# A change to a kernel

A Trainium2 kernel in raw Bass. Each change is traced through the code before it is run; then its result is given, and at the end why.

## The inputs

From the reference program:

~~~python
D_MODEL = 1024
BATCH = 1
SEQ = 1024
DEPTH = 1
D_MIX = D_MODEL
HEAD_DIM = 64
N_Q_HEADS = 8
N_KV_HEADS = 2
Q_PER_KV = N_Q_HEADS // N_KV_HEADS
D_ATTN = N_Q_HEADS * HEAD_DIM
D_CONV = D_MIX - D_ATTN
CONV_WIDTH = 31
WINDOW = 128
BLOCK = 128
N_BUCKETS = 32
MAX_EXACT = N_BUCKETS // 2
MAX_DISTANCE = 128
D_FF = int(math.ceil(8 * D_MODEL / 3 / 256) * 256)
EPS = 1e-6
D_Q = N_Q_HEADS * HEAD_DIM
D_KV = N_KV_HEADS * HEAD_DIM
D_IN = D_Q + 2 * D_KV + 2 * D_CONV
CHUNK = 64
Q_BLOCK = 128
MEM_LEN = 256
MLA_HEADS = 4
MLA_Q_RANK = 256
MLA_KV_RANK = 128
MLA_NOPE = 64
MLA_ROPE = 32
MLA_V = 128
ROPE_THETA = 10000.0
FOX_HEADS = 4
FOX_DIM = 64
CHK_HEADS = 4
CHK_DIM = 64
CHK_LEFT = 8
BAND = (CHK_LEFT + 1) * CHUNK
REL_MAX = 128
REL_SIZE = (CHUNK - 1) + REL_MAX + 1
A_WIDTH = MLA_HEADS * MLA_V
B_WIDTH = FOX_HEADS * FOX_DIM
C_WIDTH = CHK_HEADS * CHK_DIM
MIX_WIDTH = A_WIDTH + B_WIDTH + C_WIDTH
IN_WIDTH = sum(IN_SIZES)
CROSS_HEADS = 4
CROSS_DIM = 128
def setup_inputs(seed=0):
    out = dict(first_inputs(seed))
    for name, value in second_inputs(seed + 1).items():
        if name != "x":
            out[name + "_2"] = value
    return out
def setup_inputs(seed=0):
    import zlib
    import numpy as np
    out = dict(_drawn_inputs(seed))
    spreads = {}
    factors = {'attn_sinks': 8.0,
     'q_norm_2': 6.653,
     'norm_cross_2': 8.0,
     'norm_mem_2': 8.0,
     'norm_ffn_2': 2.757}
    for name, (base, spread) in spreads.items():
        noise = np.random.default_rng([zlib.crc32(name.encode()), seed]).standard_normal(out[name].shape)
        drawn = base * np.exp(spread * noise) if base else spread * noise
        out[name] = jnp.asarray(drawn.astype(out[name].dtype))
    for name, factor in factors.items():
        out[name] = (out[name] * factor).astype(out[name].dtype)
    return out
~~~

## The kernel

This version passes the check below. Parts that the changes do not touch are left out, as marked.

~~~python
import math
from contextlib import ExitStack
import numpy as np
import concourse.bass as bass
from concourse import mybir
F32 = mybir.dt.float32
F32R = mybir.dt.float32r
ACT = mybir.ActivationFunctionType
ALU = mybir.AluOpType
AX = mybir.AxisListType
S = 1024
D = 1024
NT = 8
# ... lines 14 to 19 left out
KB = 1024
RT = D ** -0.5
RING = 5
# ... lines 23 to 41 left out
    def wait_ge(self, signal, key):
        if self.counting:
            return
        value = signal.at[key]
        if self.met.get(signal.sem.name, 0) < value:
            self.met[signal.sem.name] = value
            self.e.wait_ge(signal.sem, value)
# ... lines 49 to 83 left out
        src = w[:, c0:c0 + n].rearrange("(k p) c -> p k c", p=128)
# ... lines 85 to 158 left out
        src = I["w_uq_2"][0][k * 128:(k + 1) * 128, :].rearrange("p (h c) -> p h c", h=4)
# ... lines 160 to 188 left out
def build(nc, ctx, I, out_dram):
    BASE = 16512
    off = {"stage": BASE, "wh": BASE + 8 * KB, "wl": BASE + (8 + 4 * RING) * KB}
    off["ah"] = off["wl"] + 4 * RING * KB
    off["al"] = off["ah"] + 32 * KB
    off["extra"] = SCRATCH + 128
    off["sg"] = off["al"] + 32 * KB
    off["big"] = off["sg"] + 4 * KB
    off["small"] = off["big"] + 88 * KB
    def sb(name, shape, at, dt=F32):
        return nc.alloc_sbuf_tensor_at(name, shape, dt, offset=at)
    def big(name, shape, kb, dt=F32):
        return sb(name, shape, off["big"] + int(kb * KB), dt)
    P = ctx.enter_context(nc.psum_tensor("P", [128, 8, 512], F32))
    PF = P[:, :, :].rearrange("p b n -> p (b n)")
    stage = [sb(f"stage{i}", [128, 1024], off["stage"] + 4 * KB * i) for i in range(2)]
    WH = [sb(f"wh{i}", [128, 1024], off["wh"] + 4 * KB * i, F32R) for i in range(RING)]
    WL = [sb(f"wl{i}", [128, 1024], off["wl"] + 4 * KB * i, F32R) for i in range(RING)]
    WS = [sb(f"ws{i}", [128, 1024], off["wl"] + 4 * KB * i) for i in range(RING)]
    stage += [sb("stage2", [128, 1024], off["sg"]), big("stage3", [128, 1024], 72)]
    AH = sb("ah", [128, 8, 1024], off["ah"], F32R)
    AL = sb("al", [128, 8, 1024], off["al"], F32R)
    SG = [sb(f"sg{i}", [128, 512], off["sg"] + 2 * KB * i) for i in range(2)]
    at = off["small"]
    smalls = {}
    for name, n in (("ident", 128), ("nhalf", 8), ("epsc", 8), ("sinks", 8), ("nsink", 8), ("warm", 8), ("stats", 480),
                    ("ra", 64), ("causal", 128), ("fbias", 1)):
        smalls[name] = sb(name, [128, n], at)
# ... lines 217 to 220 left out
    PE, AC, DV, PL = Port(), Port(), Port(), Port()
# ... lines 222 to 228 left out
    wh, ah, cp, ex, sq, gl = (signal(AC, "act_" + n) for n in (
        "weight_hi", "rows_hi", "copies", "exps", "squares", "gates"))
    al, ev, xn, res, mx, sm, tap, zf, wd = (signal(DV, "dve_" + n) for n in (
        "rows_lo", "evacuated", "normed", "residual", "maxima", "small", "taps", "fills", "weight_lo"))
    wl, rs, ro, pz = (signal(PL, "pool_" + n) for n in ("weight_lo", "inverse_roots", "rope", "fills"))
# ... lines 234 to 237 left out
    l_const, l_misc, l_b1, l_b2, l_mem, l_kv, l_gout, l_nar, l_fb, l_rq, l_xkv = (landing("l_" + n) for n in (
        "const", "misc", "b1", "b2", "mem", "kv", "gout", "nar", "fb", "rq", "xkv"))
# ... lines 240 to 247 left out
    signals = [mm, tp, sc, pv, wh, ah, cp, ex, sq, gl, al, ev, xn, res, mx, sm, tap, zf, wd, wl, rs, ro, pz, ws, l_const,
               l_misc, l_b1, l_b2, l_mem, l_kv, l_gout, l_nar, l_fb, l_rq, l_xkv, *l_stage, *l_gb, *l_xr, *l_h,
               *l_x0, l_cw, l_last, *l_sk, *l_out, *l_ff, *l_raw, *l_t2, *l_xd, su]
    def after(port, stage_name):
        for other in engines:
            if stage_name in other.stage_end:
                port.wait_ge(*other.stage_end[stage_name])
# ... lines 255 to 311 left out
        for before in ring_before[user]:
# ... lines 313 to 323 left out
    def lows(n):
        return (wd if n in lows_by_dve else wl), n
# ... lines 326 to 334 left out
    def slot_free(port, n):
        before = slot_before[n]
        if before is not None:
            (name, i), (down_name, j) = in_sevens(before), in_downs(before)
            if name:
                port.wait_ge(*((wd, (name, (i // 2, "A22"))) if i < 4 else (wl, (name, (i // 2, "S4")))))
# ... lines 341 to 356 left out
    def send_to(c):
        e = AC.e
        while sent[0] < min(c + 1, len(plan)):
            n = sent[0]
            if in_sevens(n)[0] is None and in_downs(n)[0] is None:
                AC.wait_ge(l_stage[place(n)], n)
                ring_free(AC, (None, n))
                e.activation(WH[n % RING][:, 0:plan[n][0]], stage[place(n)][:, 0:plan[n][0]], ACT.Copy).then_inc(*wh.up(n))
            sent[0] += 1
    def low_half(port, n, sig):
        w = plan[n][0]
        port.wait_ge(wh, n)
        port.e.tensor_tensor(WL[n % RING][:, 0:w], stage[place(n)][:, 0:w], WH[n % RING][:, 0:w].bitcast(F32),
                             ALU.subtract).then_inc(*sig.up(n))
    def low_to(c):
        while lowered[0] < min(c + 1, len(plan)):
            n = lowered[0]
            if n not in lows_by_dve and in_sevens(n)[0] is None and in_downs(n)[0] is None:
                low_half(PL, n, wl)
# ... lines 376 to 467 left out
    XN = [big(f"xn{i}", [128, 1024], kb) for i, kb in enumerate((8, 12, 48, 52))]
    XP = [big(f"xp{i}", [128, 1024], kb) for i, kb in enumerate((16, 20, 32, 36))] + XN
    class Pass:
# ... lines 471 to 473 left out
        def __init__(self, name, number, old, g_post, g_pre, new, began):
            self.name, self.p, self.old, self.g_post, self.g_pre, self.new = name, number, old, g_post, g_pre, new
            self.began, self.xn, self.gb0 = began, XN, GB[0]
# ... lines 477 to 516 left out
        def xn_of(self, t):
            return self.xn[t % len(self.xn)]
        def junk_free(self, t):
            if t >= len(self.xn):
# ... lines 521 to 530 left out
        def residual_dve(self, t, free=()):
# ... lines 532 to 536 left out
            if t >= 2:
                DV.wait_ge(sq, (self.name, "h", t - 2))
                DV.wait_ge(xn, (self.name, t - 2))
# ... lines 540 to 572 left out
        def norm_dve(self, t):
            DV.wait_ge(rs, (self.name, "r2", t))
            DV.wait_ge(l_gb[1], self.name)
            DV.e.scalar_tensor_tensor(self.xn_of(t)[:, :], HT[t % 2][:, :], norm_cols(self.p, t)[7], GB[1][:, :], ALU.mult,
                                      ALU.mult).then_inc(*xn.up((self.name, t)))
        def turn_pe(self, t, banks):
            transposes(self.xn_of(t), 8, (self.name, t), banks, (xn, (self.name, t)))
# ... lines 580 to 583 left out
        def store(self, t):
            cs = slice(512 if t == 3 else 0, 1024)
            SP.wait_ge(xn, ("final", t))
            SP.e.dma_start(out_dram[128 * t:128 * t + 128, cs], XN[t % 4][:, cs]).then_inc(*l_out[t % 4].up(t))
    ALS = sb("als", [128, 8, 1024], off["al"])
# ... lines 589 to 600 left out
    class PairedPass(Pass):
        in_rows = 4
        def __init__(self, *a):
            super().__init__(*a)
            self.xn, self.gb0 = XP, GP
# ... lines 606 to 622 left out
        def turn(self, t, banks, freed):
# ... lines 624 to 626 left out
            PE.wait_ge(xn, (self.name, t))
# ... lines 628 to 786 left out
    def input_loads():
        e = SP.e
        def row(t):
            if t >= 6:
                SP.wait_ge(xn, ("x", t - 6))
# ... lines 792 to 830 left out
    def mixer1_loads():
# ... lines 832 to 834 left out
        after(SP, "u0")
# ... lines 836 to 848 left out
    def x_norm(t):
        DV.wait_ge(rs, ("x", t))
        DV.wait_ge(l_gb[1], "x")
        DV.e.scalar_tensor_tensor(n0[t % 4][:, :], x0[t % 6][:, :], norm_cols(1, t)[7], GB[1][:, :], ALU.mult,
                                  ALU.mult).then_inc(*xn.up(("x", t)))
    def x_turn_pe(t):
        transposes(n0[t % 4], 8, ("x", t), X_BANKS[t], (xn, ("x", t)))
# ... lines 856 to 958 left out
        src, dst = hp[:, c, w + a:w + b], acc[:, c, a:b]
# ... lines 960 to 975 left out
    def mixer1_act():
# ... lines 977 to 1020 left out
        def kv_copy(name, th):
            b = KVQ_BANKS[name][th]
            AC.wait_ge(mm, (name, 0, th))
            after(AC, "u0")
# ... lines 1025 to 1045 left out
    def mixer1_dve():
# ... lines 1047 to 1071 left out
        DV.wait_ge(xn, ("x", 5))
# ... lines 1073 to 1112 left out
    def mixer1_pool():
# ... lines 1114 to 1120 left out
        after(PL, "u0")
# ... lines 1122 to 1127 left out
    MH = sb("mh", [128, 8, 256], off["ah"] + 16 * KB, F32R)
    ML = sb("ml", [128, 8, 256], off["al"] + 16 * KB, F32R)
    mem_sq = sb("mem_sq", [128, 1024], off["ah"] + 16 * KB)
    memx = [sb(f"memx{i}", [128, 1024], off["ah"] + (24 + 4 * i) * KB) for i in range(2)]
    gmem = sb("gmem", [128, 1024], off["al"] + 24 * KB)
    xk_out = sb("xk_out", [128, 4, 256], off["al"] + 28 * KB)
    xv_out = sb("xv_out", [128, 2, 512], off["ah"] + 24 * KB)
# ... lines 1135 to 1141 left out
    def swa_steps():
        for i in range(N1 + 3):
# ... lines 1144 to 1151 left out
            for tb in conv_step(i):
                yield i, ("yc", tb)
# ... lines 1154 to 1169 left out
    def mem_loads():
        e = SP.e
        after(SP, "q3")
# ... lines 1173 to 1180 left out
    def swa_pe():
# ... lines 1182 to 1219 left out
        def conv_turn(tb):
            b = SWA_BANK["yc", tb]
            claim(b, cp, ("yc", tb))
# ... lines 1223 to 1226 left out
            ins.then_inc(*tp.up(("yc", tb)))
        def mem_turn(i, g):
            b = SWA_BANK["mem", i, g]
            claim(b, al, ("mem", i, g))
            PE.wait_ge(xn, ("mem", i))
# ... lines 1232 to 1283 left out
    def swa_act():
# ... lines 1285 to 1304 left out
        for i in range(N1 + 3):
# ... lines 1306 to 1313 left out
            for tb in conv_step(i):
                AC.wait_ge(tp, ("yc", tb))
                e.activation(yc1[tb][:, :], P[:, SWA_BANK["yc", tb], :], ACT.Copy).then_inc(*cp.up(("yc", tb)))
# ... lines 1317 to 1341 left out
    def swa_dve():
# ... lines 1343 to 1387 left out
        def conv_stat(tb):
            bs, mv = conv_cols(tb)[0:2]
            DV.wait_ge(cp, ("yc", tb))
            e.bn_stats(bs, yc1[tb][:, :]).then_inc(*sm.up(("bn", tb)))
            DV.wait_ge(sm, ("bn", tb))
            e.bn_aggr(mv, bs).then_inc(*sm.up(("mv", tb)))
        def conv_norm(tb):
            mv, r = conv_cols(tb)[1], conv_cols(tb)[3]
            DV.wait_ge(rs, ("yc", tb))
            e.tensor_scalar(yc1[tb][:, :], yc1[tb][:, :], mv[:, 0:1], r, ALU.subtract, ALU.mult).then_inc(
                *xn.up(("yc", tb)))
        for i in range(N1 + 3):
# ... lines 1400 to 1418 left out
            if i in (7, 8):
                k = i - 7
                DV.wait_ge(rs, ("mem", k))
                e.scalar_tensor_tensor(memx[k][:, :], memx[k][:, :], mem_cols(k)[2], gmem[:, :], ALU.mult,
                                       ALU.mult).then_inc(*xn.up(("mem", k)))
# ... lines 1424 to 1432 left out
    def swa_pool():
        for i in range(N1 + 3):
# ... lines 1435 to 1439 left out
            for tb in conv_step(i - 1):
                bs, mv, v, r = conv_cols(tb)
                inverse_rms(mv[:, 1:2], epsc[:, 0:1], v, r, ("yc", tb), (sm, ("mv", tb)))
# ... lines 1443 to 1449 left out
    def z_turn(th, c):
        b = LN_BANKS[th][c]
        claim(b, gl, ("z", th, c))
        for tb in range(4 * th, 4 * th + 4):
            PE.wait_ge(xn, ("yc", tb))
# ... lines 1455 to 1535 left out
    def out_began(port):
        after(port, "mixer1")
    def wo_began(port):
        after(port, "mla")
        stored(port, "ffn1")
    def co_began(port):
        after(port, "cross")
        stored(port, "wo")
    def down_began(name):
        def began(port):
            port.wait_ge(mm, (name, (NF - 1, "S4")))
            port.wait_ge(wl, (name, (NF - 1, "S4")))
# ... lines 1548 to 1552 left out
    class DownPass(Pass):
# ... lines 1554 to 1557 left out
        def previous(self, t, n=4):
            i = ORDER.index(t) - n
            return ORDER[i] if i >= 0 else None
        def old_rows(self, t):
            i = ORDER.index(t) % 4
# ... lines 1563 to 1641 left out
        def norm_dve(self, t):
            DV.wait_ge(rs, (self.name, "r2", t))
            DV.wait_ge(l_gb[1], self.name)
            DV.e.scalar_tensor_tensor(self.xn_of(t)[:, :], CR[t][:, :], norm_cols(self.p, t)[7], GB[1][:, :], ALU.mult,
                                      ALU.mult).then_inc(*xn.up((self.name, t)))
# ... lines 1647 to 1658 left out
        def last_norm_dve(self):
            DV.wait_ge(sm, ("last", 1))
            DV.wait_ge(rs, (self.name, "r2", 3))
            DV.e.tensor_scalar(XN[3][:, 512:1024], HT[1][:, 512:1024], norm_cols(self.p, 3)[7], None, ALU.mult).then_inc(
                *xn.up((self.name, 3)))
# ... lines 1664 to 1666 left out
    class LoadedPass(PairedPass):
        def early_loads(self):
            e = SP.e
            after(SP, "xq")
# ... lines 1671 to 1676 left out
        def start_loads(self):
            pass
# ... lines 1679 to 1702 left out
        def residual_dve(self, t, free=()):
            h, x = HT[t % 2], XR[t % 2]
            if t >= 2:
                DV.wait_ge(sq, (self.name, "h", t - 2))
                DV.wait_ge(xn, (self.name, t - 2))
# ... lines 1708 to 1720 left out
        def norm_dve(self, t):
# ... lines 1722 to 1725 left out
            DV.e.scalar_tensor_tensor(n[:, 512:1024], HT[t % 2][:, 512:1024], r, GB[1][:, 512:1024], ALU.mult,
                                      ALU.mult).then_inc(*xn.up((self.name, t)))
# ... lines 1728 to 1794 left out
    def wo_ready(j, p, t):
        k = WO_ORDERS[j][p]
        return [(al, (("mla" if k < 4 else "fox" if k < 6 else "chunk", t), 0))]
    def wo_order(j, p):
        return WO_ORDERS[j][p]
    def co_ready(j, p, t):
        return [(al, (("cross", t), 0))]
# ... lines 1802 to 1807 left out
    SB = big("sb", [128, 4, 512], 76)
# ... lines 1809 to 1814 left out
    ES = {u: sb(f"es{i}", [128, 512], off["extra"] + 2 * KB * i) for i, u in enumerate(EARLY_SUMS)}
    ES[2, "S2"] = ES[0, "S2"]
    class Ffn:
# ... lines 1818 to 1831 left out
        def lower_there(self, m, op):
            by_dve = op not in ("A11", "A12") if m < 2 else (m, op) in self.third_lows
            return wd if by_dve else wl, (self.name, (m, op))
# ... lines 1835 to 1962 left out
        def upper(self, u):
# ... lines 1964 to 1972 left out
            AC.e.activation(hi, src, ACT.Copy).then_inc(*wh.up((self.name, (m, op))))
# ... lines 1974 to 2103 left out
        def down_upper(self, u):
# ... lines 2105 to 2121 left out
            AC.e.activation(self.weight_place(u)[0], self.weight_whole(u), ACT.Copy).then_inc(
                *wh.up((self.name, "d", u)))
# ... lines 2124 to 2136 left out
        def lower_dve(self, m, op):
# ... lines 2138 to 2140 left out
            DV.wait_ge(wh, (self.name, (m, op)))
# ... lines 2142 to 2292 left out
        def down_lower(self, u):
# ... lines 2294 to 2299 left out
            DV.wait_ge(wh, (self.name, "d", u))
# ... lines 2301 to 2387 left out
        def lower(self, m, op):
# ... lines 2389 to 2391 left out
            PL.wait_ge(wh, (self.name, (m, op)))
            PL.e.tensor_tensor(lo, src, hi.bitcast(F32), ALU.subtract).then_inc(*wl.up((self.name, (m, op))))
# ... lines 2394 to 2476 left out
    class Heads:
# ... lines 2478 to 2480 left out
        biased = False
        paired_from = None
# ... lines 2483 to 2496 left out
        def paired(self, x):
            return self.paired_from is not None and x >= self.paired_from
        def steps(self):
            return self.n + (3 if self.paired_from is None else 6)
# ... lines 2501 to 2521 left out
                AC.wait_ge(tp, (self.kind, "pair", x - 4))
            AC.e.activation(self.pairs_out[x // 2 % 2][:, :], P[:, 6, 0:128], ACT.Copy).then_inc(
                *cp.up((self.kind, "pair", x)))
        def pair_turn_pe(self, x):
            i, h = self.at(x)
            if h == 1:
                claim(7, ev, (self.kind, "o", i))
            PE.wait_ge(cp, (self.kind, "pair", x))
            PE.e.transpose(P[:, 7, 64 * h - 64:64 * h + 64], self.pairs_out[x // 2 % 2][:, :], ident[:, :]).then_inc(
# ... lines 2531 to 2536 stand in the diff
            for it in range(self.steps()):
                if it < self.n:
                    i, h = self.at(it)
                    (W, size, _), a, p = self.view(it), self.width(i)[0], self.pairs[it % len(self.pairs)]
                    claim(p[0], freed, (self.kind, it))
                    if W > 512:
                        claim(p[1], freed, (self.kind, it))
                    self.inputs_ready(PE, it)
                    for w in range(0, W, size):
                        n = min(size, W - w)
                        keys = self.k(h, a + w, a + w + n)
                        for y, part in enumerate(keys):
                            ins = e.matmul(P[:, p[w // size], 0:n], self.q(h, i), part, start=y == 0,
                                           stop=y == len(keys) - 1)
                            if y == 0 and w + n == W and self.mask_on_pe(it):
                                e.matmul(P[:, p[w // size], n - 128:n], ident_r[:, :], causal_r[:, :], start=False,
# ... lines 2553 to 2560 stand in the diff
                    for g in range(0, nb, 4):
                        b, w = turn_bank((self.kind, x, g)), min(4, nb - g)
                        claim(b, ev if self.turns_by_dve(x, g) else cp, (self.kind, "pt", x, g))
                        PE.wait_ge(ex, (self.kind, x))
                        for j in range(w):
                            ins = e.transpose(P[:, b, 128 * j:128 * j + 128],
                                              self.probs[x % 3][:, 128 * (g + j):128 * (g + j) + 128], ident[:, :])
                        ins.then_inc(*tp.up((self.kind, x, g)))
                if it % 2 and self.paired(it - 4) and it - 4 < self.n:
# ... lines 2570 to 2572 left out
                if it >= 3 and not self.paired(it - 3):
# ... lines 2574 to 2580 left out
                    for kb in range(nb):
                        ins = e.matmul(P[:, b, self.dv * h:self.dv * h + self.dv], self.pt(x, kb, 1)[:, 0, :],
# ... lines 2583 to 2587 left out
            if self.paired_from is None:
                self.later_pe(self.steps() + 1)
            self.before_last_turn()
            if self.kind != "mla":
                self.last_turn_pe()
        def last_turn_pe(self):
            self.later_pe(self.steps() + (2 if self.paired_from is None else 1))
            PE.ends(self.kind)
        def before_last_turn(self):
            pass
        def filling_act(self, it):
            pass
# ... lines 2600 to 2617 left out
        def act(self):
            e = AC.e
            self.began(AC)
            for it in range(self.steps()):
# ... lines 2622 to 2628 left out
                if it < self.n:
# ... lines 2630 to 2632 left out
                    if self.biased:
                        AC.wait_ge(mx, (self.kind, it))
                    else:
                        AC.wait_ge(sm, (self.kind, "nm", it))
                    if it >= 3:
                        AC.wait_ge(*self.last_turn(it - 3))
                    e.activation(dst, dst if self.biased else src, ACT.Exp, bias=head_cols(it)[0],
                                 scale=-1.0 if self.biased else 1.0, accum_out=head_rows(i)[0][:, h:h + 1]).then_inc(*ex.up((self.kind, it)))
                if self.row_at(it, 6, 9) is not None:
                    self.square(self.row_at(it, 6, 9))
                if it in self.sends:
# ... lines 2644 to 2651 stand in the diff
            AC.wait_ge(ev, (self.kind, "o", i))
            if i >= 2:
                AC.wait_ge(rs, (self.kind, i - 2))
            AC.e.activation(self.junk(i), self.outs[i % len(self.outs)][:, :], ACT.Square, scale=n ** -0.5,
                            accum_out=s).then_inc(*sq.up((self.kind, i)))
        def dve(self):
            e = DV.e
            self.began(DV)
            for it in range(self.steps()):
                if 2 <= it <= self.n + 1 and not self.paired(it):
# ... lines 2662 to 2671 left out
                if i is not None:
                    rsum, rden = head_rows(i)
                    b, x = 7 if self.paired(4 * i) else 6 + i % 2, 4 * i + 3
                    DV.wait_ge(ex, (self.kind, x))
                    e.reciprocal(rden, rsum).then_inc(*sm.up((self.kind, "rden", i)))
                    DV.wait_ge(sm, (self.kind, "rden", i))
                    DV.wait_ge(*((tp, (self.kind, "pair", x)) if self.paired(x) else (pv, (self.kind, x))))
                    self.out_free(i)
                    e.tensor_tensor(self.outs[i % len(self.outs)][:, :].rearrange("p (h d) -> p h d", h=self.nh),
                                    P[:, b, 0:self.nh * self.dv].rearrange("p (h d) -> p h d", h=self.nh),
# ... lines 2682 to 2690 stand in the diff
        def turned_dve(self, it):
            pass
        def out_free(self, i):
            if i >= 2:
                DV.wait_ge(tp, ((self.kind, i - 2), 0))
        def maximum(self, x):
            W, _, src = self.view(x)
            DV.wait_ge(sc, (self.kind, x))
            self.mask(x, W, src)
            DV.e.tensor_reduce(head_cols(x)[0], src, AX.X, ALU.max, negate=True).then_inc(*sm.up((self.kind, "nm", x)))
# ... lines 2701 to 2705 left out
        def pool(self):
            for i in range(NT):
                self.roots(i)
            PL.ends(self.kind)
        def roots(self, i):
            s, v, r = group_cols(i)
            inverse_rms(s, epsc[:, 0:1], v, r, (self.kind, i), (sq, (self.kind, i)))
        def scaled(self, i, dst, g):
            DV.wait_ge(rs, (self.kind, i))
            DV.wait_ge(l_gout, "all")
            DV.e.scalar_tensor_tensor(dst, self.outs[i % len(self.outs)][:, :], group_cols(i)[2], g, ALU.mult,
                                      ALU.mult).then_inc(*xn.up((self.kind, i)))
# ... lines 2718 to 2723 left out
    yc = big("yc", [128, 8, 256], 62.5)
    gout = sb("gout", [128, 1024], off["sg"])
    fqs = big("fqs", [128, 4, 1024], 70.5, F32R)
    fk1 = big("fk1", [128, 4, 1024], 16, F32R)
    fk2 = [sb(f"fk2_{i}", [128, 1024], off["extra"] + 4 * KB * i, F32R) for i in range(3)] + [big("fk2_3", [128, 1024], 4, F32R)]
    fb = sb("fb", [128, 4, 1024], off["al"])
# ... lines 2730 to 2757 left out
    def chunk_sp():
        e = SP.e
        load_to(first["cv"] + 1)
        after(SP, "cq")
        stored(SP, "ffn1")
        e.dma_start(gout[:, :], I["out_norm_2"][0].partition_broadcast(128)).then_inc(*l_gout.up("all"))
# ... lines 2764 to 2779 left out
    def chunk_in_act():
        e = AC.e
        c = first["chunk"]
        def queries(m, th):
            AC.wait_ge(mm, ("cq", m, th))
            after(AC, "ffn1")
# ... lines 2786 to 2789 left out
        def keys(m, th):
            AC.wait_ge(mm, ("ck", m, th))
            after(AC, "cq")
# ... lines 2793 to 2819 left out
    def chunk_in_dve():
        e = DV.e
        def queries(m, th):
            DV.wait_ge(ah, ("cq", m, th))
            after(DV, "ffn1")
# ... lines 2825 to 2830 left out
        def keys(m, th):
            DV.wait_ge(ah, ("ck", m, th))
            after(DV, "cq")
# ... lines 2834 to 2857 left out
    class Chunked(Heads):
        kind, dv, biased = "chunk", 64, True
        probs = [big(f"s2_{i}", [128, 640], 50 + 2.5 * i) for i in range(3)]
        turned = [big(f"pt2_{i}", [128, 5, 128], 57.5 + 2.5 * i) for i in range(2)]
        outs = [big("o2", [128, 256], 86.5)]
# ... lines 2863 to 2880 left out
        def began(self, port):
            after(port, "chunk_in")
# ... lines 2883 to 2890 left out
        def junk(self, i):
            return yc[:, i, :]
        def out_free(self, i):
            if i >= 1:
                DV.wait_ge(xn, ("chunk", i - 1))
# ... lines 2896 to 2901 left out
        def later_act(self, it):
            pass
        def later_dve(self, it):
            if it >= 7 and it % 4 == 3:
                i = (it - 7) // 4
                self.scaled(i, yc[:, i, :], gout[:, 768:1024])
        def pool(self):
            for i in range(NT):
                if i < 2:
                    low_to(self.sends[3 + 3 * i])
                self.roots(i)
            PL.ends(self.kind)
    chunked = Chunked()
# ... lines 2915 to 2918 left out
    ident_r = sb("ident_r", [128, 128], off["extra"] + 14 * KB, F32R)
    causal_r = sb("causal_r", [128, 128], off["extra"] + 14 * KB + 512, F32R)
# ... lines 2921 to 2967 left out
    def narrow_sp():
        e = SP.e
        after(SP, "chunk")
# ... lines 2971 to 2987 left out
    def narrow_pe():
        def turn(t):
            b = narrow_turn_bank(t)
            claim(b, al, ("nar", t))
            PE.wait_ge(ev, ("nar", t))
# ... lines 2993 to 2995 left out
            ins.then_inc(*tp.up(("nar", t)))
# ... lines 2997 to 3007 left out
        token_group("nar", first["narrow"], 2, 420, narrow_bank, ev, "ffn1", lambda t: turn(t - 1) if t else None)
# ... lines 3009 to 3024 left out
    def narrow_act():
        e = AC.e
        after(AC, "chunk")
        def turned(t):
            b, cs = narrow_turn_bank(t), slice(128 * t, 128 * t + 128)
            AC.wait_ge(tp, ("nar", t))
            e.activation(CH[:, :, cs], P[:, b, 0:384].rearrange("p (k c) -> p k c", k=3), ACT.Copy).then_inc(
                *ah.up(("nar", t)))
            e.activation(kpe[64:96, cs], P[64:96, b, 384:512], ACT.Copy)
            e.activation(fl[0:4, cs], P[0:4, b, 384:512], ACT.Copy).then_inc(*cp.up(("nar", t)))
        for t in range(NT):
            b, T, s = narrow_bank(t), tt_ring[t % 2], narrow_cols(t)[0]
            AC.wait_ge(mm, ("nar", t))
            if t >= 2:
                AC.wait_ge(tp, ("nar", t - 2))
            e.activation(T[:, 0:256], P[:, b, 0:256], ACT.Square, accum_out=s[:, 0:1])
            e.activation(T[:, 256:384], P[:, b, 256:384], ACT.Square, accum_out=s[:, 1:2]).then_inc(*sq.up(("nar", t)))
# ... lines 3042 to 3066 left out
    def narrow_dve():
        e = DV.e
        after(DV, "chunk")
# ... lines 3070 to 3072 left out
        def turned(t):
            b, cs = narrow_turn_bank(t), slice(128 * t, 128 * t + 128)
            DV.wait_ge(ah, ("nar", t))
            DV.wait_ge(cp, ("nar", t))
            e.tensor_tensor(CL[:, :, cs], P[:, b, 0:384].rearrange("p (k c) -> p k c", k=3), CH[:, :, cs].bitcast(F32),
                            ALU.subtract).then_inc(*al.up(("nar", t)))
        for t in range(NT):
            b, T = narrow_bank(t), tt_ring[t % 2]
            s, v, r = narrow_cols(t)
            DV.wait_ge(sq, ("nar", t))
# ... lines 3083 to 3095 left out
            DV.wait_ge(rs, ("nar", t))
            e.scalar_tensor_tensor(T[:, 0:256], P[:, b, 0:256], r[:, 0:1], gq[:, 0:256], ALU.mult, ALU.mult)
            e.scalar_tensor_tensor(T[:, 256:384], P[:, b, 256:384], r[:, 1:2], gq[:, 256:384], ALU.mult,
                                   ALU.mult).then_inc(*ev.up(("nar", t)))
# ... lines 3100 to 3103 left out
        after(DV, "narrow")
# ... lines 3105 to 3119 left out
        fox_queries_dve(0, 1)
    def narrow_pool():
        for t in range(NT):
            _, v, r = narrow_cols(t)
            inverse_root(v, r, ("nar", t), (sm, ("nar_v", t)))
        PL.ends("narrow")
        low_to(first["uq"])
        PL.ends("fqk")
    CHUNK_TURNS = (0, 3, 7, 11, 15, 19, 23, 25)
    class Fox(Heads):
# ... lines 3130 to 3136 stand in the diff
        squares = [big(f"sq3_{i}", [128, 256], 60 + i) for i in range(2)]
        sends = {1: first["uq"] + 1}
        gain = (512, 768)
        k0 = 4
        def pt(self, x, g, w):
            return self.turned[x % len(self.turned)][g // 4][:, g % 4:g % 4 + w, :]
        def width(self, i):
            return 0, 128 * i + 128
        def q(self, h, i):
            return fqs[:, h, 128 * i:128 * i + 128]
        def k(self, h, a, b):
            return [fk1[:, h, a:b], fk2[h][:, a:b]]
        def v(self, h, kb):
            return fv[:, kb, 64 * h:64 * h + 64]
# ... lines 3151 to 3156 left out
                port.wait_ge(cp, "causal")
                port.wait_ge(cp, ("fv", NT - 1))
        def mask_on_pe(self, x):
            return self.kind == "fox"
        def began(self, port):
            after(port, "fqk")
        def maximum(self, x):
            W, _, src = self.view(x)
            DV.wait_ge(l_nar, "all")
            DV.wait_ge(sc, (self.kind, x))
# ... lines 3167 to 3177 stand in the diff
        def filling_act(self, it):
            if it == 3:
                fox_queries_act(1, 1)
            if it in (6, 7, 9, 10):
                fox_keys_act(it // 3 - 2, 1, it % 3)
        def filling_dve(self, it):
            if it == 3:
                fox_queries_dve(1, 1)
            if it in (7, 8, 10, 11):
                fox_keys_dve((it - 1) // 3 - 2, 1, (it - 1) % 3)
        def junk(self, i):
            return self.squares[i % 2][:, :]
        def turn_key(self, it):
            if self.row_at(it, 9, 11) is not None:
                return self, self.row_at(it, 9, 11)
            if self.kind == "fox" and it in CHUNK_TURNS:
                return chunked, CHUNK_TURNS.index(it)
            return None, 0
        def turns_by_dve(self, x, g):
            return x >= 16 and (x + g // 4) % 2
        def turn_args(self, who, i, it):
            n = who.nh * who.dv // 128
            return n, (who.kind, i), (6 if self.paired(it) else 6 + i % 2,)
        def later_pe(self, it):
            self.filling_pe(it)
            who, i = self.turn_key(it)
            if who:
                n, key, banks = self.turn_args(who, i, it)
                src = yc[:, i, :] if who is chunked else self.outs[i % 2]
                transposes(src, n, key, banks, (xn, (who.kind, i)))
        def later_act(self, it):
            who, i = self.turn_key(it)
            if who:
                n, key, banks = self.turn_args(who, i, it)
                transposed_hi(n, key, banks, i, 6 if who is chunked else self.k0)
        def later_dve(self, it):
            i = self.row_at(it, 7, 10)
            if i is not None:
                self.scaled(i, self.outs[i % 2][:, :], gout[:, self.gain[0]:self.gain[1]])
        def turned_dve(self, it):
            self.filling_dve(it)
            who, i = self.turn_key(it)
            if who:
                n, key, banks = self.turn_args(who, i, it)
# ... lines 3222 to 3229 stand in the diff
    mk = big("mk", [128, 4, 1024], 72)
    mv_ = big("mv", [128, 8, 512], 8)
    ropeq = big("ropeq", [128, 1024], 4)
    rtmp = [big(f"rtmp{i}", [128, 512], 28 + 2 * i) for i in range(2)]
    MS = 96 ** -0.5
    def mla_sp():
        SP.wait_ge(sc, ("fox", 4 * NT - 1))
        SP.e.dma_start(ropeq[64:128, :], I["c_ropeq"]).then_inc(*l_rq.up("all"))
        load_to(first["wo"] + 6)
    MLA_LATER = [("mq", 0), ("mk", 0), ("mk", 1), ("mq", 1), ("mk", 2), ("mk", 3), ("mq", 2), ("mv", 4), ("mv", 5), ("mq", 3),
                 ("mv", 6), ("mv", 7)]
    ROPES = [(h, th) for th in range(2) for h in range(4)]
# ... lines 3242 to 3248 stand in the diff
        claim(b, ev, ("mq", h, th))
        PE.wait_ge(*lows(c))
        PE.wait_ge(al, ("nar", NT - 1))
        for i in range(2):
            ws = slice(512 * i + 128 * h, 512 * i + 128 * h + 128)
            ins = mm3(P[:, b, :], WH[c % RING][:, ws], WL[c % RING][:, ws], CH[:, i, cs], CL[:, i, cs], i == 0, i == 1)
        ins.then_inc(*mm.up(("mq", h, th)))
        chunk_done[c] = (mm, ("mq", h, th))
    def mla_keys_pe(h, th):
        c = first["uq"] + 1
        b, cs, ws = mla_bank("mk", h, th), slice(512 * th, 512 * th + 512), slice(192 * h, 192 * h + 128)
        claim(b, cp, ("mk", h, th))
        PE.wait_ge(*lows(c))
        mm3(P[:, b, :], WH[c % RING][:, ws], WL[c % RING][:, ws], CH[:, 2, cs], CL[:, 2, cs], True, True).then_inc(
            *mm.up(("mk", h, th)))
    def mla_values_pe(t):
        c = first["uq"] + 1
        b, cs = mla_bank("mv", t, t // 4), slice(128 * t, 128 * t + 128)
        vh, vl = (w[c % RING][:, 0:768].rearrange("p (h c) -> p h c", h=4)[:, :, 64:192] for w in (WH, WL))
        claim(b, cp, ("mv", t))
        mm3(P[:, b, :].rearrange("p (h c) -> p h c", h=4), CH[:, 2, cs], CL[:, 2, cs], vh, vl, True, True).then_inc(
# ... lines 3270 to 3278 stand in the diff
        src = P[:, mla_bank(name, x, th), :]
        key, cs = ((name, x) if name == "mv" else (name, x, th)), slice(512 * th, 512 * th + 512)
        AC.wait_ge(mm, key)
        if name == "mq":
            ins = AC.e.activation(mq[0:64, x, cs], src[0:64, :], ACT.Copy, scale=MS)
        elif name == "mk":
            ins = AC.e.activation(mk[0:64, x, cs], src[0:64, :], ACT.Copy)
        else:
# ... lines 3287 to 3296 stand in the diff
        n = ROPES.index((h, th))
        b, cs = mla_bank("mq", h, th), slice(512 * th, 512 * th + 512)
        DV.wait_ge(cp, ("mq", h, th))
        DV.wait_ge(l_rq, "all")
        e.scalar_tensor_tensor(mq[64:96, h, cs], P[64:96, b, :], MS, ropeq[64:96, cs], ALU.mult, ALU.mult)
        if n >= 2:
            DV.wait_ge(ro, ROPES[n - 2])
        e.scalar_tensor_tensor(rtmp[n % 2][64:96, :], P[96:128, b, :], MS, ropeq[96:128, cs], ALU.mult,
                               ALU.mult).then_inc(*ev.up(("mq", h, th)))
    def mla_key_rope_dve(h, th):
# ... lines 3307 to 3331 stand in the diff
        outs = [sb("o4_0", [128, 512], off["extra"] + 12 * KB), sb("o4_1", [128, 512], off["sg"] + 2 * KB)]
        squares = [sb("sq4_0", [128, 512], off["al"] + 2 * KB), big("sq4_1", [128, 512], 52)]
        sends = {14: first["wo"], 17: first["wo"] + 1, 19: first["wo"] + 2, 21: first["wo"] + 3, 23: first["wo"] + 4}
        gain = (0, 512)
        k0 = 0
        def q(self, h, i):
            return mq[0:96, h, 128 * i:128 * i + 128]
        def k(self, h, a, b):
            return [mk[0:96, h, a:b]]
        def v(self, h, kb):
            return mv_[:, kb, 128 * h:128 * h + 128]
        def inputs_ready(self, port, it):
            if it < 4:
                port.wait_ge(ro, (it, 0))
                port.wait_ge(ev, ("mk_pe", it, 0))
                port.wait_ge(cp, ("mk", it, 0))
            if it == 3:
                port.wait_ge(cp, ("mv", 3))
            if it == 16:
                port.wait_ge(ro, (3, 1))
                port.wait_ge(ev, ("mk_pe", 3, 1))
                port.wait_ge(cp, ("mk", 3, 1))
                port.wait_ge(cp, ("mv", 7))
        def filling_pe(self, it):
            if it < len(MLA_LATER):
                name, x = MLA_LATER[it]
                if name == "mv":
                    mla_values_pe(x)
                else:
                    (mla_queries_pe if name == "mq" else mla_keys_pe)(x, 1)
        def filling_act(self, it):
            if 1 <= it <= len(MLA_LATER):
                name, x = MLA_LATER[it - 1]
                mla_copy_act(name, x, 1)
# ... lines 3366 to 3373 stand in the diff
            for h in range(2):
                mla_rope_pool(h, 1)
            PL.wait_ge(ro, (1, 1))
            self.roots(0)
            PL.wait_ge(rs, (self.kind, 0))
            mla_rope_pool(2, 1)
            PL.wait_ge(ro, (2, 1))
            self.roots(1)
            PL.wait_ge(rs, (self.kind, 1))
            mla_rope_pool(3, 1)
            PL.wait_ge(ro, (3, 1))
            self.roots(2)
            low_to(first["wo"] + 1)
            self.roots(3)
            low_to(first["wo"] + 3)
            self.roots(4)
            low_to(first["wo"] + 4)
            for i in range(5, NT):
                self.roots(i)
            PL.ends(self.kind)
        def began(self, port):
            after(port, "mla_in")
        def mask(self, x, W, src):
            DV.e.memset(src[0:64, W - 64:W], NEG).then_inc(*zf.up(("mla", x)))
            DV.wait_ge(zf, ("mla", x))
# ... lines 3399 to 3405 left out
    def xq_sp():
        e = SP.e
        after(SP, "wo")
# ... lines 3409 to 3423 left out
    def xq_act():
        e = AC.e
        c = first["xq"]
        def queries(m, th):
            AC.wait_ge(mm, ("xq", m, th))
            after(AC, "wo")
# ... lines 3430 to 3442 left out
        queries(2, 1)
        queries(3, 0)
        queries(3, 1)
        AC.ends("xq")
    def xq_dve():
        for turn in wo_pass.last_turns:
            wo_pass.turn_dve(*turn)
        DV.ends("xq")
    def xq_pool():
# ... lines 3452 to 3458 stand in the diff
        probs = [big(f"p5_{i}", [128, 256], i) for i in range(3)]
        turned = [big(f"pt5_{i}", [128, 2, 128], 3 + i) for i in range(2)]
        outs = [big(f"o5_{i}", [128, 512], 6 + 2 * i) for i in range(2)]
        sends = {3: first["co"] + 2, 6: first["co"] + 3}
        def width(self, i):
            return 0, 256
        def q(self, h, i):
            return xq[:, h, 128 * i:128 * i + 128]
        def k(self, h, a, b):
# ... lines 3468 to 3475 left out
        def began(self, port):
            after(port, "xq")
            stored(port, "wo")
        def square(self, i):
            pass
        def mask(self, x, W, src):
            pass
        def turn_key(self, it):
            return (self, (it - 7) // 4) if it >= 7 and it % 4 == 3 else (None, 0)
        def later_pe(self, it):
            who, i = self.turn_key(it)
            if who:
                transposes(self.outs[i % 2], 4, ("cross", i), (6 + i % 2,), (ev, ("cross", "o", i)))
        def later_act(self, it):
            who, i = self.turn_key(it)
            if who:
                transposed_hi(4, ("cross", i), (6 + i % 2,), i, 0)
        def later_dve(self, it):
            pass
        def turned_dve(self, it):
            who, i = self.turn_key(it)
            if who:
                transposed_lo(4, ("cross", i), (6 + i % 2,), i, 0)
        def pool(self):
            low_to(first["co"] + 3)
            PL.ends("cross")
    cross = Cross()
    def tensor_program():
# ... lines 3504 to 3510 left out
        chunked.pe()
        narrow_pe()
        fox.pe()
# ... lines 3514 to 3518 left out
        cross.pe()
# ... lines 3520 to 3522 left out
    def scalar_program():
# ... lines 3524 to 3529 left out
        chunked.act()
        narrow_act()
        fox.act()
# ... lines 3533 to 3536 left out
        cross.act()
        rows_act(co_pass, first["co"], 4, ffn2.first_units_act)
        ffn2.act()
    def vector_program():
# ... lines 3541 to 3546 left out
        chunked.dve()
        narrow_dve()
        fox.dve()
# ... lines 3550 to 3553 left out
        cross.dve()
        rows_dve(co_pass)
        ffn2.dve()
    def pool_program():
# ... lines 3558 to 3563 left out
        chunked.pool()
        narrow_pool()
        fox.pool()
# ... lines 3567 to 3570 left out
        cross.pool()
# ... lines 3572 to 3647 left out
~~~

## The check

Each version is built for the chip and then run in the instruction-level simulator with its race detector on. The run must end, and the outputs must be finite and agree with the reference within bounds. A version can fail by a data race, a semaphore race, a deadlock, NaN or inf, wrong values, a read of memory that it has not written, or a refusal by the build. The simulator fills memory that was never written with NaN and refuses most reads of bytes that still belong to an earlier tile. The race detector takes semaphore waits and drains, with what follows from them, as order. Queue order serves between TensorE's matmuls and transposes, except in the row-tile case below; on another engine it does not order a compute instruction's write after an earlier compute instruction's read, whatever the distance. It also counts as data races, when nothing orders them, two engines on one PSUM bank and 32-partition quadrant, reads included; two matmuls from different row tiles of one tiling mode into one bank and quadrant; and two Pool instructions in which different Q7 cores both read or both write the same 16 partitions, the cores being counted from each operand's start partition. A wait on an engine's compute instruction covers its earlier compute instructions. Most reads of SBUF or PSUM bytes last written under another tensor's name are refused, padding included.

## Change 1, to the kernel above

~~~diff
--- before.py
+++ after.py
@@ -2531,6 +2531,10 @@
                 *tp.up((self.kind, "pair", x)))
         def ending_pe(self, it):
             pass
+        def ending_act(self, it):
+            pass
+        def ending_dve(self, it):
+            pass
         def pe(self):
             e = PE.e
             freed = mx if self.biased else ex
@@ -2553,8 +2557,8 @@
                                          stop=False, skip_group_check=True)
                     ins.then_inc(*sc.up((self.kind, it)))
                 if self.paired(it):
+                    self.ending_pe(it)
                     self.later_pe(it)
-                    self.ending_pe(it)
                 if 2 <= it <= self.n + 1:
                     x = it - 2
                     nb = self.view(x)[0] // 128
@@ -2644,8 +2648,10 @@
                     send_to(self.sends[it])
                 if not self.paired(it):
                     self.later_act(it)
+                self.ending_act(it)
             for it in range(self.steps(), self.steps() + 3):
                 self.later_act(it)
+                self.ending_act(it)
             AC.ends(self.kind)
         def square(self, i):
             s, n = group_cols(i)[0], self.nh * self.dv
@@ -2682,9 +2688,11 @@
                                     rden.unsqueeze(2).to_broadcast([128, self.nh, self.dv]),
                                     ALU.mult).then_inc(*ev.up((self.kind, "o", i)))
                 self.later_dve(it)
+                self.ending_dve(it)
             for it in range(self.steps(), self.steps() + 3):
                 self.turned_dve(it if self.paired_from is not None else it - 1)
                 self.later_dve(it)
+                self.ending_dve(it)
             if self.paired_from is None:
                 self.turned_dve(self.steps() + 2)
             DV.ends(self.kind)
@@ -3130,7 +3138,7 @@
         kind, dv, biased, paired_from = "fox", 64, True, 16
         probs = [sb(f"p3_{i}", [128, 1024], off["ah"] + 4 * KB * i) for i in range(3)]
         turned = [[sb(f"pt3_0{i}", [128, 4, 128], off["ah"] + 12 * KB + 2 * KB * i) for i in range(2)],
-                  [sb("pt3_10", [128, 4, 128], off["extra"] + 12 * KB), big("pt3_11", [128, 4, 128], 56)],
+                  [sb("pt3_10", [128, 4, 128], off["extra"] + 12 * KB), sb("pt3_11", [128, 4, 128], off["wl"] + 12 * KB)],
                   [sb(f"pt3_2{g}", [128, 4, 128], off["wh"] + (12 + 2 * g) * KB) for g in range(2)]]
         pairs_out = [big(f"po3_{i}", [128, 128], 86.5 + i / 2) for i in range(2)]
         outs = [big(f"o3_{i}", [128, 256], 58 + i) for i in range(2)]
@@ -3167,11 +3175,24 @@
             DV.wait_ge(l_fb, (1 if W > 512 else 0, 3))
             self.negated_maximum(x, src, self.probs[x % 3][:, 0:W], fb[:, x % 4, 0:W])
         def before_last_turn(self):
-            for h in (2, 3):
-                mla_queries_pe(h, 0)
+            for h in (1, 2):
+                mla_keys_pe(h, 0)
         def ending_pe(self, it):
-            if it in (self.n, self.n + 2):
-                mla_queries_pe((it - self.n) // 2, 0)
+            if it in (self.n, self.n + 2, self.n + 3, self.n + 4):
+                mla_queries_pe((self.n, self.n + 2, self.n + 3, self.n + 4).index(it), 0)
+            if it == self.n + 5:
+                mla_keys_pe(0, 0)
+        def ending_act(self, it):
+            if self.n + 2 <= it <= self.n + 5:
+                mla_copy_act("mq", it - self.n - 2, 0)
+            if it in (self.n + 6, self.n + 7):
+                mla_copy_act("mk", it - self.n - 6, 0)
+        def ending_dve(self, it):
+            if it in (self.n + 1, self.n + 2):
+                for h in range(2):
+                    mla_key_rope_dve(2 * (it - self.n - 1) + h, 0)
+            if it in (self.n + 3, self.n + 5, self.n + 6):
+                mla_rope_dve((self.n + 3, self.n + 5, self.n + 6).index(it), 0)
         def filling_pe(self, it):
             if it < 9:
                 fox_later_pe(1 + it // 3, range(3 * (it % 3), min(8, 3 * (it % 3) + 3)))
@@ -3222,8 +3243,11 @@
                 transposed_lo(n, key, banks, i, 6 if who is chunked else self.k0)
         def pool(self):
             low_to(first["uq"] + 1)
-            for i in range(NT):
+            for i in range(NT - 1):
                 self.roots(i)
+            mla_rope_pool(0, 0)
+            self.roots(NT - 1)
+            PL.wait_ge(xn, (self.kind, NT - 1))
             PL.ends(self.kind)
     fox = Fox()
     mq = big("mq", [128, 4, 1024], 56)
@@ -3242,7 +3266,7 @@
     def mla_bank(name, x, th):
         if th:
             return 1 if name == "mq" else 3
-        return x if name == "mq" else x + 4
+        return x if name == "mq" else (4, 5, 7, 6)[x]
     def mla_queries_pe(h, th):
         c = first["uq"]
         b, cs = mla_bank("mq", h, th), slice(512 * th, 512 * th + 512)
@@ -3270,9 +3294,10 @@
             *mm.up(("mv", t)))
         chunk_done[c] = (mm, ("mv", t))
     def mla_in_pe():
-        for h in range(4):
-            mla_keys_pe(h, 0)
-        for t in range(4):
+        for t in range(2):
+            mla_values_pe(t)
+        mla_keys_pe(3, 0)
+        for t in range(2, 4):
             mla_values_pe(t)
         PE.ends("mla_in")
     def mla_copy_act(name, x, th):
@@ -3287,10 +3312,8 @@
             ins = AC.e.activation(mv_[:, x, :], src, ACT.Copy)
         ins.then_inc(*cp.up(key))
     def mla_in_act():
-        after(AC, "fox")
-        for name in ("mq", "mk", "mv"):
-            for x in range(4):
-                mla_copy_act(name, x, 0)
+        for name, x in (("mk", 2), ("mv", 0), ("mv", 1), ("mk", 3), ("mv", 2), ("mv", 3)):
+            mla_copy_act(name, x, 0)
         AC.ends("mla_in")
     def mla_rope_dve(h, th):
         e = DV.e
@@ -3307,25 +3330,21 @@
         cs = slice(512 * th, 512 * th + 512)
         DV.e.tensor_copy(mk[64:96, h, cs], kpe[64:96, cs]).then_inc(*ev.up(("mk_pe", h, th)))
     def mla_in_dve():
-        after(DV, "fox")
-        DV.wait_ge(cp, ("nar", NT - 1))
-        for h in range(4):
-            mla_key_rope_dve(h, 0)
-            mla_rope_dve(h, 0)
+        mla_rope_dve(3, 0)
         DV.ends("mla_in")
     def mla_rope_pool(h, th):
         o = mq[64:96, h, 512 * th:512 * th + 512]
         PL.wait_ge(ev, ("mq", h, th))
         PL.e.tensor_tensor(o, o, rtmp[ROPES.index((h, th)) % 2][64:96, :], ALU.add).then_inc(*ro.up((h, th)))
     def mla_in_pool():
-        mla_rope_pool(0, 0)
         PL.wait_ge(ro, (0, 0))
         PL.ends("mla_in")
         for h in range(1, 4):
             mla_rope_pool(h, 0)
         PL.wait_ge(ro, (3, 0))
     class Latent(Fox):
-        kind, dv, biased, paired_from, ending_pe = "mla", 128, False, None, Heads.ending_pe
+        kind, dv, biased, paired_from = "mla", 128, False, None
+        ending_pe, ending_act, ending_dve = Heads.ending_pe, Heads.ending_act, Heads.ending_dve
         maximum, turns_by_dve, before_last_turn = Heads.maximum, Heads.turns_by_dve, Heads.before_last_turn
         probs = [sb(f"p4_{i}", [128, 1024], off["extra"] + 4 * KB * i) for i in range(3)]
         turned = [[big(f"pt4_{i}{g}", [128, 4, 128], (24, 32)[g] + 2 * i) for g in range(2)] for i in range(2)]
@@ -3366,8 +3385,8 @@
         def filling_dve(self, it):
             if it in (1, 4, 7, 10):
                 mla_rope_dve(it // 3, 1)
-            if it in (11, 12, 13, 14):
-                mla_key_rope_dve(it - 11, 1)
+            if it in (5, 6, 8, 9):
+                mla_key_rope_dve((5, 6, 8, 9).index(it), 1)
         def junk(self, i):
             return self.squares[i // 4][:, :]
         def pool(self):
@@ -3452,7 +3471,8 @@
         low_to(first["co"] + 1)
         PL.ends("xq")
     class Cross(Fox):
-        kind, dv, biased, paired_from, ending_pe = "cross", 128, False, None, Heads.ending_pe
+        kind, dv, biased, paired_from = "cross", 128, False, None
+        ending_pe, ending_act, ending_dve = Heads.ending_pe, Heads.ending_act, Heads.ending_dve
         pairs = ((0,), (1,), (2,), (3,))
         pt, maximum, turns_by_dve, before_last_turn = Heads.pt, Heads.maximum, Heads.turns_by_dve, Heads.before_last_turn
         filling_act, mask_on_pe = Heads.filling_act, Heads.mask_on_pe
~~~

### Trace

1. Hunks in order.
- `ending_act`/`ending_dve` are added as empty hooks. In `pe`, `ending_pe` moves before `later_pe`. `act` and `dve` call the new hooks at each loop end and in three tail trips.
- `pt3_11` moves from big 56 to `off["wl"] + 12 KB`.
- Fox now issues mq 0..3 on PE at it = n, n+2, n+3, n+4, and mk 0 at n+5; mk 1, 2 come before the last turn. It copies mq 0..3 on ACT at n+2..n+5 and mk 0, 1 at n+6, n+7. On DVE it does the key ropes at n+1, n+2 and the query ropes 0, 1, 2 at n+3, n+5, n+6.
- Fox's Pool program does rope (0,0) before `roots(7)` and waits for xn 7.
- mk banks at th 0 become (4, 5, 7, 6). `mla_in_*` shrink, and two `after(..., "fox")` and one `DV.wait_ge(cp, ("nar", NT - 1))` go.
- Latent and Cross take the empty hooks. Latent's key ropes for th 1 move to it 5, 6, 8, 9.

2. Numbers. For fox n = 32 and `steps()` = 38, so it runs 0..37, with a tail of 38, 39, 40. The hooks on ACT land as mq 0 at 34, mq 1 at 35, mq 2 at 36, mq 3 at 37, mk 0 at 38 and mk 1 at 39.

3. `pt3_11`. The tile is 2 KiB, in the first half of ring slot 3's low half. `turned[2]` already occupies all of `WH[3]` in the same phase. Could another writer be using `WL[3]`? Fox's `low_to(first["uq"] + 1)` sends nothing beyond the uq pair, and the next `send_to` is MLA's at it 14, behind `after(port, "mla_in")`. The line that first claims the slot for fox is left out, so only the later side is closed here. The move frees big 56..58, which is mq 0's th 0 half.

4. mk over `fqs`. mk spans big 72..88, and head h at th 0 takes 72+4h..74+4h. `fqs` spans 70.5..86.5, so the overlap is queries cols 384..896 of each head. The first writes are the DVE key ropes at it 33. Has PE finished reading? `maximum(31)` on DVE waited `DV.wait_ge(sc, (self.kind, x))`, covering every score matmul. ACT's mk copies come after ex 31, which sits behind the same score matmuls. The removed `cp ("nar", 7)` wait is replaced by `DV.wait_ge(cp, ("nar", t))` in `narrow_dve`'s `turned`. That overlap is safe.

5. `rtmp` and `ropeq`. `rtmp` at big 28..32 covers `fk1` head 3; `ropeq` at 4..8 covers `fk2_3`. The DVE writes start at it 35, after sc 31, and the DMA has `SP.wait_ge(sc, ("fox", 4 * NT - 1))`, with DVE waiting on `l_rq`. Both reads of the keys are finished by then.

6. mq over fox's other tiles. mq starts at big 56 with 4 KiB per head, and th 0 is the first 2 KiB: head 0 is 56..58, head 1 is 60..62, head 2 is 64..66, head 3 is 68..70. The fox tiles in that range are:
- `outs` at 58..60, which falls in head 0's th 1 half and is untouched at th 0;
- `yc` at 62.5..70.5, under heads 2 and 3. Its last PE read is chunk turn 7 at it 25, and ACT awaits such turns in `transposed_hi` before it 36;
- `squares` = `big(f"sq3_{i}", [128, 256], 60 + i)`, that is 60..61 and 61..62, which lies wholly in head 1's th 0 half.

7. When is the last `squares` write? `self.row_at(it, 6, 9)` drives `square`. The body of `row_at` is left out, but the unpaired offsets are pinned by PE: x = 4i+3 gets its product at it = x+3 = 4i+6. Fox is paired from 16, so row 7 squares at 28+9 = 37. The dataflow agrees. The pair product for x = 31 is issued at it 34, then come at it 35 (`it % 2 and self.paired(it - 4)`) the ACT copy of `pairs_out` and the PE pair turn, and then the DVE product `ev ("fox", "o", 7)`, which `square` awaits. `junk(7)` is `squares[1]`, at 61..62, on all 128 partitions.

8. Head 1 by hand:
- ACT it 35: `mq[0:64, 1, 0:512]` is written at 60..62.
- DVE it 36: the row product increments `ev ("fox","o",7)`; at it 37 `ending_dve` runs `mla_rope_dve(1, 0)`, which writes `mq[64:96, 1, 0:512]`, again 60..62.
- ACT it 37: `AC.wait_ge(ev, (self.kind, "o", 7))`, `AC.wait_ge(rs, ("fox", 5))`, then Square into `sq3_1` at 61..62.

Does anything order the last two? Rope 1 waits `cp ("mq", 1, 0)`, an ACT instruction from it 35, before the square, and `l_rq`. Its n = 1 < 2, so it has no `ro` wait. DVE's next wait that covers square 7 is `rs ("fox", 7)` in `scaled(7)`. By the same offsets (`row_at(it, 7, 10)`) that is it 38, after the rope. In the other direction, the square waits only for the product issued before the rope. So DVE and ACT both write partitions 64..96 of 61..62 KiB with no wait between them. Previously every mq write on ACT and DVE stood behind `after(..., "fox")`; that is the wait the diff removed.

9. Consequence beyond the race: the square also overwrites the queries in `mq[0:64, 1, 256:512]` that ACT copied two trips earlier. MLA's PE reads of head 1 for i = 2, 3 would then meet bytes last written under `sq3_1`. That read comes much later.

10. Pool and deadlock. Fox's Pool rope (0,0) waits ev mq 0 from DVE it 35, and no DVE step before it needs `rs 7`. Rope 2 at 38 waits `ro (0,0)`, which Pool issues after `roots(6)`. `roots(7)` waits sq 7 from it 37. Rope 3 waits `ro (1,0)`, behind `xn 7`, and DVE issues xn 7 before it. No cycle.

11. Banks. mq 0..3 use banks 0..3 through `claim(b, ev, ...)`. mk 2 takes bank 7 and mk 3 bank 6, each through `claim(b, cp, ...)`. The body of `claim` is left out; the printed calls name the release signal each time.

12. Weighing. The overlap of `sq3_1` with mq head 1 follows from printed offsets. Its two writers are unordered on every schedule, and their accesses precede MLA's read of the foreign name. The forecast is a data race between ACT's square of row 7 and DVE's query rope of head 1, with the refused read as the later symptom.

Verdict before the run: it fails with a data race (chance of passing: 5 in 100).

### Result

The version failed with a data race.

~~~text
RaceCondition: Single-core race (core 0)
WRITE(sq3_1_249) without proper synchronization with prior op WRITE(mq_250) which is Activation instruction #1062, but this WRITE is only synchronized with Activation instructions through #1061.
Prior Instruction I-15153 : ACT Activation wait:S[pe_products]>=358 out=[dt.float32@mq_250_set+1024:[[4096, 64], [1, 512]]] in=[dt.float32@P_set+512:[[4096, 64], [1, 512]], 0, 0.10206207261596575, 0] func=ActivationFunctionType.Copy  update:S[act_copies]++1
Current Instruction I-15158 : ACT Activation wait:S[pool_inverse_roots]>=136 out=[dt.float32@sq3_1_249_set:[[256, 128], [1, 256]], dt.float32@stats_78_set+375:[[480, 128], [1, 1]]] in=[dt.float32@o3_1_247_set:[[256, 128], [1, 256]], 0, 0.0625, 0] func=ActivationFunctionType.Square  update:S[act_squares]++1
~~~

## Trying a fix

Steps 6 to 8 found this overlap. The message names another pair on it: Activation copy #1062 wrote `mq` at +1024, head 1, and ACT's square into `sq3_1` is synchronized only through #1061. The repair must take `squares` off 60..62; moving only a rope leaves this pair.

~~~diff
--- before.py
+++ after.py
@@ -3143,5 +3143,5 @@
         pairs_out = [big(f"po3_{i}", [128, 128], 86.5 + i / 2) for i in range(2)]
         outs = [big(f"o3_{i}", [128, 256], 58 + i) for i in range(2)]
-        squares = [big(f"sq3_{i}", [128, 256], 60 + i) for i in range(2)]
+        squares = [sb(f"sq3_{i}", [128, 256], off["wl"] + (14 + i) * KB) for i in range(2)]
         sends = {1: first["uq"] + 1}
         gain = (512, 768)
~~~

Each square is 1 KiB, so both fill 14..16 KiB of the low ring, the half of slot 3 that `pt3_11` leaves. Fox starts after `fqk`, and slot 3's high half already holds fox tiles, so the slot is likely idle until MLA's sends. Nothing of `mq` is then overwritten. The risks are a left-out tile in that half, and a second race among the early MLA steps that this one hid. Chance of passing: 80 in 100.

The patched version failed with a data race.

~~~text
RaceCondition: Serialization hazard (Pool instruction with Q7 core 0 reading SBUF partitions 64-79 then Pool instruction with Q7 core 4 reading SBUF partitions 64-79): the earlier instruction is Pool instruction #404 and engine Pool is only synchronized with Pool instructions through #403 when the current instruction issues; two Q7 cores both reading, or both writing, the same 16 SBUF partitions at the same time can corrupt data and hang the Pool engine (seen on trn2 hardware). Make the Pool engine wait for the earlier instruction's completion before it issues the current one.
Earlier instruction:
I-22223 :  PL TensorTensor wait:S[dve_evacuated]>=363 out=[dt.float32@mq_250_set+262144:[[4096, 32], [1, 512]]] in=[dt.float32@mq_250_set+262144:[[4096, 32], [1, 512]], dt.float32@rtmp0_254_set+32768:[[512, 32], [1, 512]]] op=AluOpType.add  update:S[pool_rope]++1
Current instruction:
[cut]
~~~

### A second try, on top of the first

The square's race is gone; a second fault of the change, which that one hid, now shows. Pool #404 adds into `mq` at +262144, which is 64 rows of 4096: head 0, th 0, partitions 64..95, with `rtmp0`. That is `mla_rope_pool(0, 0)` in fox's Pool program. Cores count from the operand's start, so core 0 reads 64..79. The current instruction is cut; the next Pool work is `self.roots(NT - 1)`, likely over 128 partitions, where core 4 reads 64..79. Its wait on `sq` does not cover the rope. Before the change `PL.wait_ge(ro, (0, 0))` followed the rope directly; the diff left it behind, after row 7. It belongs between the two. Ahead of the rope, its `ev` wait covers row 6 through DVE's `rs` wait in `scaled(6)`. The `xn` wait covers row 7 before rope (1, 0).

~~~diff
--- before.py
+++ after.py
@@ -3247,4 +3247,5 @@
                 self.roots(i)
             mla_rope_pool(0, 0)
+            PL.wait_ge(ro, (0, 0))
             self.roots(NT - 1)
             PL.wait_ge(xn, (self.kind, NT - 1))
~~~

Pool then starts row 7 only when the rope is complete, so no two cores share 64..79. The rope needs only DVE's `ev` from it 35, which waits on nothing that Pool issues after the rope, so no cycle arises. The same wait in `mla_in_pool` becomes redundant and `met` drops it. Later ropes start at 64 alike, and MLA's own rows already have waits. The remaining risk is a further hidden race or stale name in MLA. Chance of passing: 85 in 100.

The patched version passed the check.

With both edits the version passed; it was not run on a chip. The patch cures both faults and gives up no part of the change. The free half of slot 3 and the 128 partitions of row 7 were guesses at left-out lines. The current instruction is cut from the second message, so that it belongs to row 7 is inferred from the order of the Pool program. "The repair must take `squares` off 60..62" is too strong: the reported pair needs only row 7's junk moved, or the copy held back behind row 7's square.

## Why change 1 failed

The rule comes from the check: on ACT, queue order does not order two writes of the same bytes; a wait or a drain, or what follows from them, must cover the earlier one. Before the change, `after(AC, "fox")` in `mla_in_act` held every such copy behind all squares.

A chip would be harmed as well (not run). The square is issued after the copy and overwrites queries that `q(1, 2)` and `q(1, 3)` read later, so the data is wrong even when each write ends before the next begins.

The second fault falls under the check's Pool rule: two instructions in which different Q7 cores both read, or both write, the same 16 partitions need a completion wait or an explicit drain between them.

The trace in hindsight. The forecast was right in the kind of fault and in the overlap, but the pair of writers in step 12 is not the one reported. Steps 6 to 8 decided it, by placing `sq3_1` inside mq head 1.

Step 8 names ACT's square against DVE's `mla_rope_dve(1, 0)`. With the product of row 7 ahead of that rope, as step 8 has it, that pair is unordered too, but the run stopped at ACT against ACT. Step 9 saw that overwrite but did not test it as a race.

The it 37 of step 7 rests on the left-out `row_at`. The message agrees that the copy precedes the square.

Step 10 tested Pool for deadlock only. It did not ask which cores the rope and the row beside it use, although `Latent.pool` has waits between such instructions. The run after the first patch stopped on that rope, and the patched version passed once the wait followed it.

To carry over. When a phase's first writes are moved into the tail of the phase before, list every scratch tile of the old phase under the new tensor, junk outputs of Square included. Compare the last trip that writes each with the first trip of the new writer, on the same engine too. On Pool, also compare the start partitions of the operands of any two instructions with no completion wait between them, and move a completion wait together with the instruction it follows.
